# A change to a kernel

A Trainium2 kernel in raw Bass. Each change is traced through the code before it is run; then its result is given, and at the end why.

## The inputs

From the reference program:

~~~python
D_MODEL = 1024
BATCH = 1
SEQ = 128
DEPTH = 2
DEC_BATCH = 1
DEC_SEQ = 512
PAST_LEN = 128
GRID_W = 64
HEAD_DIM = 64
GQA_HEADS = 8
GQA_KV_HEADS = 2
GQA_GROUP = GQA_HEADS // GQA_KV_HEADS
GLA_HEADS = 4
GLA_DK = 64
GLA_DV = 128
GLA_RANK = 16
GLA_TAU = 16.0
GLA_CHUNK = 64
DIFF_HEADS = 4
DIFF_DV = 2 * HEAD_DIM
N_BRANCH = 3
BRANCH_W = 512
FFN_HIDDEN = ((8 * D_MODEL + 3 * 256 - 1) // (3 * 256)) * 256
ROPE_THETA = 10000.0
Q_BLOCK = 128
EPS = 1e-6
SPLIT_SIZES = (
    GQA_HEADS * HEAD_DIM, GQA_KV_HEADS * HEAD_DIM, GQA_KV_HEADS * HEAD_DIM,
    GLA_HEADS * GLA_DK, GLA_HEADS * GLA_DK, GLA_HEADS * GLA_DV, 2 * GLA_RANK, GLA_HEADS * GLA_DV,
    DIFF_HEADS * 2 * HEAD_DIM, DIFF_HEADS * 2 * HEAD_DIM, DIFF_HEADS * DIFF_DV,
    N_BRANCH * D_MODEL,
)
N_IN = sum(SPLIT_SIZES)
kernel_name = 'hybrid_diffusion_gqa_gla_diffattn_step'
~~~

The reference program's inputs, by name, type and shape:

~~~text
x_prompt: float32 [1, 128, 1024]
x_sample: float32 [1, 512, 1024]
c: float32 [1, 1024]
cache_gqa_k: float32 [1, 2, 128, 2, 64]
cache_gqa_v: float32 [1, 2, 128, 2, 64]
state_gla: float32 [1, 2, 2, 4, 64, 128]
cache_diff_k: float32 [1, 2, 128, 4, 2, 64]
cache_diff_v: float32 [1, 2, 128, 4, 128]
c_ctx: float32 [1024]
w_mod: float32 [2, 1024, 6144]
b_mod: float32 [2, 6144]
norm1: float32 [2, 1024]
norm2: float32 [2, 1024]
w_in: float32 [2, 1024, 6944]
gqa_q_norm: float32 [2, 64]
gqa_k_norm: float32 [2, 64]
gla_alpha_up: float32 [2, 2, 16, 256]
gla_alpha_bias: float32 [2, 2, 256]
gla_out_norm: float32 [2, 128]
diff_q_norm: float32 [2, 64]
diff_k_norm: float32 [2, 64]
diff_lambda: float32 [2, 4, 64]
diff_sub_norm: float32 [2, 128]
w_branch: float32 [2, 3, 512, 1024]
w_out: float32 [2, 1024, 1024]
w_ffn_in: float32 [2, 1024, 5632]
w_ffn_out: float32 [2, 2816, 1024]
~~~

## The kernel

This version passes the check below. Parts that the changes do not touch are left out, as marked.

~~~python
import math
from contextlib import ExitStack, contextmanager
import numpy as np
import concourse.bass as bass
from concourse import mybir
F32 = mybir.dt.float32
F32R = mybir.dt.float32r
I32 = mybir.dt.int32
ACT = mybir.ActivationFunctionType
ALU = mybir.AluOpType
AX = mybir.AxisListType
ds = bass.ds
P = 128
D = 1024
KT = D // P
DEPTH = 2
# ... lines 17 to 34 left out
W256 = 256
# ... lines 36 to 46 left out
        self.sem, self.base, self.local = sem, 0, 0
    def step(self, ins, by=1):
# ... lines 49 to 75 left out
class Stages:
    def __init__(self, nc, ctx):
        self.nc, self.ctx, self.sems = nc, ctx, {}
        at = self.at
# ... lines 80 to 85 left out
        x0, x1 = 110592, 110592 + 61440
        small = [x1 + 30720]
# ... lines 88 to 94 left out
        self.sel = place("sel", [P, 2])
# ... lines 96 to 107 left out
        self.modw = [at(f"modw{j}", [P, KT, W256], 61440 + (0, 8192, 32768, 40960)[j]) for j in range(4)]
        self.mrow = at("mrow", [P, 4, 512], 77824 + 8192)
        self.x_in = at("x_in", [P, TT, D], x0)
        self.x_n = at("x_n", [P, KT, T], x0 + 20480)
        self.x_sq = at("x_sq", [P, D], x0 + 57344)
        self.head_w = [at(f"head_w{j}", [P, KT, W256], x) for j, x in
                       enumerate((x0 + 40960, x0 + 49152, x1, x1 + 8192, 51200, 30720, x1 + 16384, 94208))]
        self.head_row = at("head_row", [P, 2, 512], x1 + 24576)
        self.lp = at("lp", [P, DEPTH, 4 * HD], x1 + 28672)
# ... lines 117 to 119 left out
        self.xrow = at("xrow", [P, 2, D], x0)
        self.lv = at("lv", [P, TT, BW], x0)
        self.lg = at("lg", [P, TT, BW], x0 + 10240)
        self.lT = at("lT", [P, 4, T], x0 + 20480)
        self.u_buf = [at(f"u{i}", [P, T], x0 + 30720 + 2560 * i) for i in range(8)]
        self.lr = at("lr", [P, T], x0 + 51200)
        self.g_t = [at(f"g_t{i}", [P, T], x0 + 53760 + 2560 * i) for i in range(3)]
        self.g_e = [at(f"g_e{i}", [P, T], x1 + 2560 * i) for i in range(2)]
        self.gmod = [at(f"gmod{j}", [P, KT, W256], x) for j, x in enumerate((61440, 69632, x0 + 51200))]
        self.gmrow = at("gmrow", [P, 512], x0 + 59392)
        self.g_s = [at(f"g_s{u}", [P, NCH, P], x) for u, x in enumerate((77824, 94208, 86016, 104448))]
        self.g_ker = at("g_ker", [P, 4, TT, P], x1)
        self.g_am = at("g_am", [P, 2, 2, 2, P], x1 + 10240)
        self.g_au = at("g_au", [32, 2, 256], x1 + 14336)
        self.g_cst = at("g_cst", [P, G_COLS], x1 + 16384)
        self.g_on = at("g_on", [P, P], x1 + 19968)
# ... lines 136 to 139 left out
        self.rq = at("rq", [P, 8, TT, P], x1)
        self.glr = at("glr", [P, TT, BW], x1 + 20480)
        self.kv = at("kv", [P, 11, TT + 1, P], x0)
        a = x0 + 33792
# ... lines 144 to 150 left out
        self.eT = at("eT", [P, 2, 10, P], a + 15360)
        self.a_st = at("a_st", [P, 36, 7], a + 25600)
        self.o_sq = at("o_sq", [P, 2, P], a + 26624)
        self.a_q = place("a_q", [P, 4, 16])
        self.oH = at("oH", [P, 12, T], x0, F32R)
        self.oL = at("oL", [P, 12, T], x0 + 30720, F32R)
        self.mix = at("mix", [P, KT, T], x1)
        self.gate = at("gate", [P, 2, T], x1 + 20480)
        self.gy = at("gy", [P, 2, T], x1 + 25600)
        n = x1 + 10240
        self.n_x = at("n_x", [P, 4, T], n)
        self.n_sq = at("n_sq", [P, 3, T], n + 10240)
        self.n_st = place("n_st", [P, 16])
        ring = [77824, 81920, 94208, 98304, 90112, 106496, 86016, 102400]
        self.ring_high = [at(f"ring_high{i}", [P, BLK], x, F32R) for i, x in enumerate(ring)]
        self.ring_low = [at(f"ring_low{i}", [P, BLK], x + 2048, F32R) for i, x in enumerate(ring)]
# ... lines 167 to 172 stand in the diff
        self.f_u = at("f_u", [P, 2, T], x0 + 46080)
        self.f_p, self.f_q, self.f_r, self.f_v = (at(f"f_{x}", [P, HALF], x0 + 51200 + 1280 * i) for i, x in enumerate("pqrv"))
        self.t_high = at("t_high", [P, 3, 4, HALF], x1, F32R)
        self.t_low = at("t_low", [P, 3, 4, HALF], x1 + 15360, F32R)
        self.t_sum = at("t_sum", [P, 3, 4, HALF], x1 + 15360)
        assert small[0] + 16512 <= 229344
        self.ps = ctx.enter_context(nc.psum_tensor("ps", [P, 8, 512], F32))
    def at(self, name, shape, offset, dt=F32):
        return self.nc.alloc_sbuf_tensor_at(name, shape, dt, offset=16512 + offset)
    def sem(self, name):
        if name not in self.sems:
            self.sems[name] = self.ctx.enter_context(self.nc.semaphore(name))
        return self.sems[name]
    @contextmanager
    def block(self):
        with self.nc.Block() as block:
# ... lines 189 to 196 left out
def high_part(nc, m, act, slot, loaded, used=None):
# ... lines 198 to 200 left out
    nc.scalar.activation(m.wH[:, slot, :], m.raw[:, slot, :], ACT.Copy).then_inc(m.sem("high_ready"), 1)
# ... lines 202 to 212 left out
def next_high(nc, m, act, nxt, *used):
# ... lines 214 to 216 left out
    nc.scalar.activation(m.wH[:, 0, 0:nxt[0]], m.raw[:, 0, 0:nxt[0]], ACT.Copy).then_inc(m.sem("next_high"), 1)
def next_low(engine, m, eng, nxt, to=None):
# ... lines 219 to 221 left out
def took_loads(sp, m, by=16):
    for slot in range(2):
        sp.sem_inc(m.sem(f"slab_loaded{slot}"), by)
def load_w_in(sp, m, d, L, c, slot, sem):
    sp.dma_start(m.raw[:, slot, :].rearrange("p (k c) -> p k c", k=KT), k_tiles(d["w_in"], L, c, W256)).then_inc(sem, 16)
# ... lines 227 to 242 left out
def load_merge(sp, m, d, L, dp, i, kind, sem):
    if kind == 0:
        load_w_in(sp, m, d, L, C_MG + i * D + dp * W256, 0, sem)
    else:
        sp.dma_start(m.raw[:, 1, 0:1024].rearrange("p (k c) -> p k c", k=4),
                     d["w_branch"][ds(L, 1), i, :, ds(dp * W256, W256)].rearrange("a (k p) c -> p (a k) c", p=P)
                     ).then_inc(sem, 16)
def load_ffn(sp, m, d, L, f0, f, slot, sem):
    raw = m.raw[:, slot, :].rearrange("p (k c) -> p k c", k=KT)
    for part in range(2):
        sp.dma_start(raw[:, :, part * P:(part + 1) * P], k_tiles(d["w_ffn_in"], L, f * P + f0 * P + part * FF, P)
# ... lines 254 to 264 left out
def row_tile(nc, m, slot, tt, bank):
    wh = m.wH[:, slot, :].rearrange("p (k c) -> p k c", k=KT)
    wl = m.wL[:, slot, :].rearrange("p (k c) -> p k c", k=KT)
    for k in range(KT):
        for q, (a, w) in enumerate(((m.hL, wh), (m.hH, wl), (m.hH, wh))):
            last = nc.tensor.matmul(m.ps[:, bank, 0:W256], tok(a[:, k, :], tt), w[:, k, :],
                                    start=(k == 0 and q == 0), stop=(k == KT - 1 and q == 2))
    return last
def k_tiles(w, L, c0, n):
    return w[ds(L, 1), :, ds(c0, n)].rearrange("a (k p) c -> p (a k) c", p=P)
def load_mod(sp, m, d, L, s):
    sp.dma_start(m.modw[s % 4][:, :, :], k_tiles(d["w_mod"], L, s * W256, W256)).then_inc(m.sem(f"mod_loaded{s % 4}"), 16)
def mod_slab(nc, pe, m, s, loaded, bank, at=None):
    pe.wait_ge(m.sem(f"mod_loaded{s % 4}"), 16 * loaded)
    return mod_groups(nc, m, m.modw[s % 4], bank, (s % 2) * W256 if at is None else at)
def mod_groups(nc, m, w, bank, at):
    for r in range(2):
        for g in range(4):
            last = nc.tensor.matmul(m.ps[MG * g:MG * g + MG, bank, at:at + W256], m.sc32[:, 4 * r + g, :],
                                    w[:, 4 * r + g, :], start=(r == 0), stop=(r == 1))
    return last
def mod_rows(nc, m, b, bank):
    return nc.scalar.activation(m.mrow[:, b:b + 2, :], m.ps[:, bank:bank + 2, :], ACT.Copy)
def turn_mod(nc, m, n, bank, at=0):
    for t in range(n):
        last = nc.tensor.matmul(m.ps[:, bank, at + 2 * t:at + 2 * t + 2], m.mrow[:, t // 4, (t % 4) * P:(t % 4 + 1) * P],
                                m.sel[:, :], start=True, stop=True)
    return last
def add_mod_bias(nc, m, L, bank, t, n, at=0):
    return nc.vector.tensor_tensor(m.mod[:, t:t + n, :],
                                   m.ps[:, bank, at:at + 2 * n].rearrange("p (t c) -> p t c", c=2),
                                   m.mb[:, L, t:t + n].unsqueeze(2).broadcast_to([P, n, 2]), ALU.add)
# ... lines 297 to 304 left out
        last = nc.tensor.matmul(m.ps[:, bank + col // 512, col % 512:col % 512 + P],
                                m.n_st[:, 5 + n:6 + n].broadcast_to([P, P]), m.cst[:, K_ID:K_ID + P],
                                start=True, stop=True)
# ... lines 308 to 323 left out
        last = nc.tensor.matmul(m.ps[:, 2 * pair + n, 0:HALF], m.g_au[0:32, dr, hp * P:(hp + 1) * P],
                                m.lr[0:32, n * HALF:(n + 1) * HALF], start=True, stop=True)
# ... lines 326 to 356 left out
    last = slice(CH - 1, CH) if UNITS[u][1] == 0 else slice(0, 1)
# ... lines 358 to 372 left out
    last = slice(CH - 1, CH) if UNITS[u][1] == 0 else slice(0, 1)
# ... lines 374 to 389 left out
def gla(nc, m, d, L, nxt):
# ... lines 391 to 396 left out
    with m.block() as block:
        @block.sync
        def _(sp):
            def load(j):
                sp.dma_start(m.gmod[MOD_BUF[j]][:, :, :], k_tiles(d["w_mod"], L, (8 + j) * W256, W256)
                             ).then_inc(m.sem(f"mod_loaded{MOD_BUF[j]}"), 16)
# ... lines 403 to 415 left out
            for j in (3, 4, 5):
                sp.wait_ge(m.sem("slab_used"), j - 2)
# ... lines 418 to 420 left out
            next_load(sp, m, nxt, 0, "slab_used", 4)
            for j in (6, 7):
                sp.wait_ge(m.sem("slab_used"), j - 1)
                load(j)
            next_load(sp, m, nxt, 1, "slab_used", 7)
# ... lines 426 to 436 left out
        def _(act):
            for u in range(4):
                act.wait_ge(m.sem("ke_turned"), u + 1)
                nc.scalar.activation(m.g_ker[:, u, :, :].rearrange("p t c -> p (t c)"),
                                     m.ps[:, 2 * u:2 * u + 2, :].rearrange("p b c -> p (b c)")[:, 0:T], ACT.Copy
                                     ).then_inc(m.sem("ke_rows"), 1)
            def rows(p):
                act.wait_ge(m.sem("slab_used"), 2 * p + 2)
                if p:
                    act.wait_ge(m.sem("mod_turned"), p)
                nc.scalar.activation(m.gmrow[:, :], m.ps[:, 3, :], ACT.Copy).then_inc(m.sem("mod_rows"), 1)
# ... lines 448 to 478 left out
        def _(pe):
# ... lines 480 to 538 left out
            def mod(p):
                if p:
                    pe.wait_ge(m.sem("mod_added"), p)
                for j in (2 * p, 2 * p + 1):
                    pe.wait_ge(m.sem(f"mod_loaded{MOD_BUF[j]}"), 16 * (MOD_BUF[:j + 1].count(MOD_BUF[j])))
                    mod_groups(nc, m, m.gmod[MOD_BUF[j]], 3, (j % 2) * W256).then_inc(m.sem("slab_used"), 1)
            def turn(p):
                pe.wait_ge(m.sem("mod_rows"), p + 1)
                for t in range(4):
                    last = nc.tensor.matmul(m.ps[:, 3, 2 * t:2 * t + 2], m.gmrow[:, t * P:(t + 1) * P], m.sel[:, :],
                                            start=True, stop=True)
                last.then_inc(m.sem("mod_turned"), 1)
# ... lines 551 to 568 left out
        def _(dve):
# ... lines 570 to 603 left out
            def add_mod(p):
                dve.wait_ge(m.sem("mod_turned"), p + 1)
                add_mod_bias(nc, m, L, 3, 16 + 4 * p, 4).then_inc(m.sem("mod_added"), 1)
# ... lines 607 to 647 left out
def project_attention(nc, m, d, L):
    WIDE = 512
    slabs = [(C_GQ, WIDE, 0), (C_GQ, WIDE, 1), (C_DQ, WIDE, 0), (C_DQ, WIDE, 1), (C_GK, W256, 1),
# ... lines 651 to 671 left out
    with m.block() as block:
# ... lines 673 to 702 left out
        def _(act):
# ... lines 704 to 717 left out
            act.sem_inc(m.sem("high_ready"), 1)
# ... lines 719 to 731 left out
            for s in range(n):
                if s + 1 < n:
                    high(s + 1)
                for tt in range(TT):
                    t = 5 * group[s] + tt
                    if slabs[s][2]:
                        act.wait_ge(m.sem("tile_done"), t + 1)
                        nc.scalar.activation(place(s)[:, :, tt, :],
                                             m.ps[:, t % 6, 0:slabs[s][1]].rearrange("p (b c) -> p b c", c=P),
                                             ACT.Copy).then_inc(m.sem("tile_copied"), 1)
                    if s == 4 and tt == 2:
                        squares(3)
                    for after, buf, b, tiles, stored, _ in turns.get(s, ()):
                        if after == tt:
# ... lines 746 to 748 left out
                            nc.scalar.activation(buf[:, b, 0:tiles, :].rearrange("p t c -> p (t c)"),
                                                 m.ps[:, 6:8, :].rearrange("p b c -> p (b c)")[:, 0:tiles * P], ACT.Copy,
# ... lines 751 to 759 left out
        def _(dve):
            order = Signal(m.sem("dve_order"))
            dve.sem_inc(m.sem("low_ready"), 1)
            def norm(q):
# ... lines 764 to 804 left out
            for s in range(n):
                if s + 1 < n:
                    low_part(nc, m, dve, s + 1, (s + 1) % 2)
                for q in units_at.get(s, ()):
                    norm(q)
# ... lines 810 to 833 left out
                            for t in range(tiles):
                                to = POS[t] if turn < 4 else t
                                last = nc.tensor.transpose(m.ps[:, 6 + to // 4, (to % 4) * P:(to % 4 + 1) * P],
                                                           buf[:, b, t, :], m.cst[:, K_ID:K_ID + P])
                            last.then_inc(m.sem("turned"), 1)
                            turn += 1
KEYS = [[0, 1, 2, 3, TT], [TT, 0, 1, 2, 3]]
def attention(nc, m, d, L, nxt):
    more = L + 1 < DEPTH
    steps = []
    for qt in range(CTX):
        for j in range(4):
            steps += [("gqa", qt, j), ("diff", qt, j)]
        steps.append(("ctx gqa" if qt < 2 else "ctx diff", CTX, 2 * (qt % 2)))
    S = len(steps)
    kind_of = [kind for kind, _, _ in steps]
# ... lines 850 to 856 stand in the diff
    def add_chunk(first, n, o, mod, by, turn=None):
        c = len(chunks)
        chunks.append((first, n, o, mod, by, sum(x[4] == by for x in chunks) + 1, turn))
        of_step[-1].append(c)
    for s, kind in enumerate(kind_of):
        of_step.append([])
        n, o = e_blocks[kind], s - 1 if s else None
        first = 0
        while n - first > 4 or (n - first == 4 and o is not None):
            add_chunk(first, 4, None, None, "act")
            first += 4
        add_chunk(first, n - first, o, None, "act" if kind == "diff" and s and kind_of[s - 1] == "gqa" else "dve")
        if s in mod_at:
            add_chunk(0, 0, None, mod_at[s], "act")
        if s in turn_at:
            add_chunk(0, 0, None, None, "dve", turn_at[s])
# ... lines 873 to 898 left out
    with m.block() as block:
        @block.sync
        def _(sp):
            for j, (layer, slab) in enumerate(mods):
                if j >= 4:
                    sp.wait_ge(m.sem("slab_used"), j - 3)
                load_mod(sp, m, d, layer, slab)
            for j in range(2):
                next_load(sp, m, nxt, j, "slab_used", len(mods) - 3 + j)
            next_loaded(sp, m, nxt)
        @block.tensor
        def _(pe):
# ... lines 911 to 969 left out
            for i in range(S + 2):
# ... lines 971 to 973 left out
                for c in of_step[s] if i else ():
# ... lines 975 to 986 left out
                    if turn is not None:
                        pe.wait_ge(*freed(mod_chunk[2 * turn + 1]))
                        for t in range(4):
                            last = nc.tensor.matmul(bank(c)[:, 2 * t:2 * t + 2], m.mrow[:, turn % 4, t * P:(t + 1) * P],
                                                    m.sel[:, :], start=True, stop=True)
                    if mod is not None:
                        last = mod_slab(nc, pe, m, mod, mod // 4 + 1, 6 + c % 2, 0)
                        last.then_inc(m.sem("slab_used"), 1)
# ... lines 995 to 1005 left out
        def _(act):
# ... lines 1007 to 1019 left out
            def copy(s, c):
                first, n, o, mod, by, _, _ = chunks[c]
                if mod is not None:
                    act.wait_ge(m.sem("slab_used"), mod + 1)
                    if mod >= 8:
                        act.wait_ge(m.sem("chunk_done"), done_of(turn_chunk[mod // 2 - 4]))
                    nc.scalar.activation(m.mrow[:, mod % 8 // 2, (mod % 2) * W256:(mod % 2 + 1) * W256],
                                         bank(c)[:, 0:W256], ACT.Copy).then_inc(m.sem("chunk_copied_act"), 1)
                elif by == "act":
                    act.wait_ge(m.sem("chunk_done"), done_of(c))
                    ins = nc.scalar.activation(m.eT[:, s % 2, first:first + n, :].rearrange("p t c -> p (t c)"),
                                               bank(c)[:, 0:n * P], ACT.Copy)
                    if o is not None:
                        _, qt, j = steps[o]
                        ins = nc.scalar.activation(m.rq[:, j, POS[qt], :], bank(c)[:, n * P:(n + 1) * P], ACT.Copy)
# ... lines 1035 to 1046 left out
            for i in range(S + 2):
# ... lines 1048 to 1058 left out
                if i == (35 if more else 28):
# ... lines 1060 to 1062 left out
        def _(dve):
# ... lines 1064 to 1128 left out
            for i in range(S + 2):
# ... lines 1130 to 1134 left out
                for c in of_step[s] if i else ():
                    first, n, o, mod, by, _, turn = chunks[c]
                    if by == "dve":
                        dve.wait_ge(m.sem("chunk_done"), done_of(c))
                        if turn is not None:
                            layer, slab = mods[2 * turn]
                            ins = add_mod_bias(nc, m, layer, 6 + c % 2, 2 * slab, 4)
# ... lines 1142 to 1147 left out
                if i == (36 if more else 30):
# ... lines 1149 to 1151 left out
            if more:
                order.step(affine(nc, m, dve, order, L + 1, 0))
def merge(nc, m, d, L, nxt):
# ... lines 1155 to 1157 left out
    with m.block() as block:
# ... lines 1159 to 1173 left out
        def _(act):
            act.sem_inc(m.sem("gates_ready"), 2)
            act.sem_inc(m.sem("high_ready"), 1)
            nc.scalar.activation(m.sml[:, 20:40], m.sml[:, 0:20], ACT.Sqrt, scale=1.0 / P,
                                 bias=m.cst[:, K_LAM + 4:K_LAM + 5]).then_inc(m.sem("o_std"), 1)
            def high(dp, s):
# ... lines 1180 to 1183 left out
                nc.scalar.activation(m.wH[:, slot, 0:n], m.raw[:, slot, 0:n], ACT.Copy).then_inc(m.sem("high_ready"), 1)
            for t in range(12):
                if t < 4:
                    nc.scalar.activation(m.oH[:, t, :], m.rq[:, t, :, :].rearrange("p t c -> p (t c)"), ACT.Copy
# ... lines 1188 to 1191 left out
                nc.scalar.activation(halves(m.oH[:, t, :]), m.ps[:, 2 * pair:2 * pair + 2, 0:HALF], ACT.Copy
# ... lines 1193 to 1195 left out
            def split(ks):
                for k in ks:
                    act.wait_ge(m.sem("mixed"), 4 * (k // 2 + 1))
                    nc.scalar.activation(m.hH[:, k, :], m.mix[:, k, :], ACT.Copy).then_inc(m.sem("mix_high"), 1)
            def round_(dp, first, last):
                for i in range(3):
# ... lines 1202 to 1208 left out
                    if last and i == 2:
                        act.wait_ge(m.sem("next_loaded0"), nxt[2])
                        act.wait_ge(m.sem("tile_done"), 12 * pairs + 2)
                        for b in range(4):
                            nc.scalar.activation(ring_block(m.ring_high, b, 4), block_raw(m, 0, nxt[0], b // 2, b % 2),
                                                 ACT.Copy).then_inc(m.sem("next_high"), 1)
# ... lines 1215 to 1223 left out
            for b in range(2):
                nc.scalar.activation(ring_block(m.ring_high, 4 + b, 4), block_raw(m, 1, nxt[0], 0, b), ACT.Copy
                                     ).then_inc(m.sem("next_high"), 1)
        @block.vector
        def _(dve):
            order = Signal(m.sem("dve_order"))
            dve.sem_inc(m.sem("low_ready"), 3)
            dve.sem_inc(m.sem("gated"), 2)
# ... lines 1232 to 1298 left out
        def _(pe):
            pe.sem_inc(m.sem("tile_done"), 4)
            steps = [(c, k) for c in range(2) for k in range(KT)]
            for t in range(4, 12):
# ... lines 1303 to 1316 left out
                for c, k in steps[2 * t - 8:2 * t - 6]:
                    last = transposed_tile(nc, m, 0, c * P, W256, KT, m.hH, m.hL, 0, c, [k])
# ... lines 1319 to 1321 left out
            def round_(dp, first):
                for i in range(3):
                    if not (first and i == 0):
                        pe.wait_ge(m.sem("low_ready"), dp * 6 + 2 * i + 3)
                        for c in range(2):
                            pe.wait_ge(m.sem("gates_ready"), dp * 6 + 2 * i + c + 1)
                            transposed_tile(nc, m, 0, c * P, W256, KT, m.hH, m.hL, 0, c).then_inc(m.sem("tile_done"), 1)
                    pe.wait_ge(m.sem("low_ready"), dp * 6 + 2 * i + 4)
                    for c in range(2):
                        pe.wait_ge(m.sem("gated"), dp * 6 + 2 * i + c + 1)
                        transposed_tile(nc, m, 1, c * P, W256, 4, m.oH, m.oL, 4 * i, 2 + c).then_inc(m.sem("tile_done"), 1)
# ... lines 1333 to 1397 left out
    before = {}
    for x in bank:
        old = [y for y in bank if bank[y] // 2 == bank[x] // 2 - 4]
        before[x] = max(old) if old else None
# ... lines 1402 to 1414 left out
def slab_size(slab):
    kind, _, nk, _ = slab
    return nk * (512 if kind == ROWS else W256)
def load_slab(sp, m, d, L, n, slab, sem):
    kind, f0, nk, s = slab
    to = m.slot_raw[n % 3][:, 0:slab_size(slab)].rearrange("p (k c) -> p k c", k=nk)
    if kind == COLS:
        sp.dma_start(to, k_tiles(d["w_in"], L, f0, W256)).then_inc(sem, 16)
    else:
        to = m.slot_raw[n % 3].rearrange("p (k c) -> p k c", k=4)
# ... lines 1425 to 1432 left out
def high_slab(nc, m, act, n, slab, loaded):
    size = slab_size(slab)
    act.wait_ge(m.sem(f"slab_loaded{n % 3}"), loaded)
    nc.scalar.activation(m.slot_high[n % 3][:, 0:size], m.slot_raw[n % 3][:, 0:size], ACT.Copy
# ... lines 1437 to 1462 left out
def copy_gla_tile(nc, m, act, slab, c, bank, done):
    kind, _, _, s = slab
    act.wait_ge(m.sem("tile_done"), done)
    if kind == ROWS:
        dst = m.lv if s < 2 else m.lg
        nc.scalar.activation(dst[:, c, :], m.ps[:, bank, :], ACT.Copy if s < 2 else ACT.Silu
                             ).then_inc(m.sem("tile_copied"), 1)
    else:
        nc.scalar.activation(halves(m.lr[:, :] if s == 4 else m.lT[:, s + c, :]), m.ps[:, bank:bank + 2, 0:HALF], ACT.Copy,
# ... lines 1472 to 1480 left out
def head(nc, m, d):
# ... lines 1482 to 1485 left out
    tiles, z_tiles, _, _, bank, before = number_tiles(slabs, {})
    lr_copied = tiles[1][0] + 1
    with m.block() as block:
        @block.sync
        def _(sp):
            def mod(q):
                sp.dma_start(m.head_w[q][:, :, :], k_tiles(d["w_mod"], 0, order8[q] * W256, W256)
                             ).then_inc(m.sem(f"mod_loaded{q}"), 16)
# ... lines 1494 to 1502 left out
            for n in range(1, N):
                if n == 2:
                    sp.wait_ge(m.sem("slab_used"), 8)
# ... lines 1506 to 1516 left out
        def _(pool):
            small = m.sem("small_params")
            pool.memset(m.sc32[:, :, :], 0.0).then_inc(m.sem("sc_zero"), 1)
            pool.dma_start(m.sel[:, :], d["const_sel"]).then_inc(m.sem("selector"), 16)
# ... lines 1521 to 1534 left out
        def _(act):
# ... lines 1536 to 1556 left out
            def rows(p):
                act.wait_ge(m.sem("slab_used"), 2 * p + 2)
                if p >= 2:
                    act.wait_ge(m.sem("mod_turned"), p - 1)
                nc.scalar.activation(m.head_row[:, p % 2, :], m.ps[:, 6 + p % 2, :], ACT.Copy).then_inc(m.sem("mod_rows"), 1)
            rows(0)
            high_slab(nc, m, act, 0, slabs[0], at_load[0])
            for p in range(4):
# ... lines 1565 to 1567 left out
                for k in (2 * p, 2 * p + 1):
# ... lines 1569 to 1576 left out
                    nc.scalar.activation(m.hH[:, k, :], m.x_n[:, k, :], ACT.Copy).then_inc(m.sem("h_high"), 1)
# ... lines 1578 to 1601 left out
        def _(dve):
# ... lines 1603 to 1623 left out
            for p in range(4):
                dve.wait_ge(m.sem("mod_turned"), p + 1)
# ... lines 1626 to 1651 left out
            dve.sem_inc(m.sem("small_done"), 1)
# ... lines 1653 to 1671 left out
        def _(pe):
# ... lines 1673 to 1691 left out
            def mod(p):
                if p >= 2:
                    pe.wait_ge(m.sem("mod_rows"), p - 1)
                if p == 1:
                    pe.wait_ge(m.sem("x_normed"), 1)
                for part in range(2):
                    pe.wait_ge(m.sem(f"mod_loaded{2 * p + part}"), 16)
                    mod_groups(nc, m, m.head_w[2 * p + part], 6 + p % 2, part * W256).then_inc(m.sem("slab_used"), 1)
            def turn(p):
                pe.wait_ge(m.sem("mod_rows"), p + 1)
                if p < 2:
                    pe.wait_ge(m.sem("x_normed"), KT)
                for t in range(4):
                    last = nc.tensor.matmul(m.ps[:, 4 + p % 2, 2 * t:2 * t + 2],
                                            m.head_row[:, p % 2, t * P:(t + 1) * P], m.sel[:, :], start=True, stop=True)
                last.then_inc(m.sem("mod_turned"), 1)
            def dense(p):
                for k in (2 * p, 2 * p + 1):
                    pe.wait_ge(m.sem("h_low"), k + 1)
                    for c in range(2):
                        last = slab_tile(nc, m, 0, c, W256, KT, m.hH, m.hL, c, k)
# ... lines 1713 to 1728 left out
            for n in range(1, N):
                pe.wait_ge(m.sem("w_low"), n + 1)
                for c, t in enumerate(tiles[n]):
# ... lines 1732 to 1739 left out
                    else:
                        for k in range(KT):
                            last = slab_tile(nc, m, n, c, W256, KT, m.hH, m.hL, bank[t] // 2, k)
# ... lines 1743 to 1750 left out
def tail_slabs(more):
# ... lines 1752 to 1755 left out
    return slabs + (gla_slabs() if more else [])
def load_tail_slab(sp, m, d, L, n, slab, sem):
# ... lines 1758 to 1763 left out
    to = m.raw[:, n % 2, 0:nk * W256].rearrange("p (k c) -> p k c", k=nk)
    if kind == OUT:
        sp.dma_start(to, k_tiles(d["w_out"], L, s * W256, W256)).then_inc(sem, 16)
    elif kind in (IN, SEVEN):
        for part in range(2):
            sp.dma_start(to[:, :, part * P:(part + 1) * P],
                         k_tiles(d["w_ffn_in"], L, (f0 + s) * P + part * FF, P)).then_inc(sem, 16)
    elif kind == BACK:
        sp.dma_start(to, d["w_ffn_out"][ds(L, 1), f0 * P:(f0 + nk) * P, s * W256:(s + 1) * W256].
                     rearrange("a (k p) c -> p (a k) c", p=P)).then_inc(sem, 16)
    else:
        sp.dma_start(to, k_tiles(d["w_in"], L, f0, W256)).then_inc(sem, 16)
def block_raw(m, n, slab, c, half):
# ... lines 1777 to 1779 left out
    w = m.raw[:, n % 2, 0:nk * W256].rearrange("p (k c) -> p k c", k=nk)
# ... lines 1781 to 1783 left out
class TailPlan:
    def __init__(self, slabs, norms):
        self.events, self.banks, self.waits, self.z = [], {}, {}, []
# ... lines 1787 to 1790 left out
        last = {}
        def take(key, banks, sem, count):
            self.banks[key] = banks
            self.waits[key] = [last[b] for b in banks if b in last]
            for b in banks:
                last[b] = (sem, count)
        for n, slab in enumerate(slabs):
            kind, f0, nk, s = slab
            if n in norms:
                freed += 1
                take(("norm", norms[n]), [2 * pair % 8, 2 * pair % 8 + 1], "tile_freed", freed)
# ... lines 1802 to 1808 left out
            if kind == SEVEN:
                ones += 1
                self.freed[n] = freed
                for j in range(7):
                    sem, count = ("tile_freed", freed + FREED_BY_DVE[j]) if j else ("p1_copied", ones)
# ... lines 1814 to 1818 left out
            elif kind == ROWS:
                if s % 2 == 0:
                    self.row_pair, pair = pair, pair + 3
                for c in range(TT):
                    key, bank = (n, c), (2 * self.row_pair + c) % 8
                    if s % 2 == 0:
                        self.banks[key], self.waits[key] = [bank], [last[bank]] if bank in last else []
                    else:
                        copied += 1
                        self.banks[key], self.waits[key], last[bank] = [bank], [], ("tile_copied", copied)
                self.blocks += [(n, k, 0, self.events[n][-1]) for k in range(4)]
            else:
                for c in range(tiles):
                    if kind == IN:
                        sem, count = "tile_freed", freed + 2
# ... lines 1834 to 1836 left out
                    else:
                        freed += 1
                        sem, count = "tile_freed", freed
# ... lines 1840 to 1859 left out
    def pair(self, key):
        return self.banks[key][0] // 2
# ... lines 1862 to 1867 left out
def tail(nc, m, d, L):
    more = L + 1 < DEPTH
    slabs = tail_slabs(more)
    N = len(slabs)
    norms = {4: 0}
    if more:
        norms[N - 7] = 1
    plan = TailPlan(slabs, norms)
    x_slabs = [range(4), range(N - 11, N - 7)] if more else [range(4)]
# ... lines 1877 to 1883 left out
            f_of[n] = count
            count += 1
    def n_x(j, k):
        return (m.n_x0 if k < 4 else m.n_x1)[:, k % 4, :] if j == 0 else m.n_x[:, k % 4, :]
    def used(b):
        return m.sem("tile_done"), plan.blocks[b - 8][3] + 1
    def block_source(b):
        n, c, half, _ = plan.blocks[b]
        slab = slabs[n]
        if slab[0] != SEVEN:
            return block_raw(m, n, slab, c, half), None
        if c in (A11, A12, A22):
            return block_raw(m, n, slab, int(c == A22), int(c != A11)), None
        return ring_block(m.ring_sum, b, 4), plan.sums[n] + {S3: 1, S1: 2, S2: 3, S4: 4}[c]
    with m.block() as block:
        @block.sync
# ... lines 1900 to 1905 stand in the diff
                if more and n == N - 4:
                    sp.wait_ge(m.sem("tile_done"), plan.events[N - 7][-1] + 1)
                    load_gla_params(sp, m, d, L + 1)
            if more:
                sp.wait_ge(m.sem("gla_params"), 6 * 16)
        @block.gpsimd
        def _(pool):
            order = Signal(m.sem("pool_order"))
            def norm(j):
                x, freed = m.xT, x_freed[j]
                pool.wait_ge(m.sem("tile_freed"), freed[0])
                order.step(nc.gpsimd.tensor_tensor(m.n_sq[:, 0, :], x[:, 0, :], x[:, 0, :], ALU.mult))
                for k in range(1, KT - 1):
                    pool.wait_ge(m.sem("tile_freed"), freed[k])
                    pool.wait_ge(m.sem("pool_order"), order.local)
                    order.step(nc.gpsimd.tensor_tensor(m.n_sq[:, 1, :], x[:, k, :], x[:, k, :], ALU.mult))
# ... lines 1922 to 1960 left out
            norm(0)
# ... lines 1962 to 1965 left out
            if more:
                norm(1)
                pool.wait_ge(m.sem("tile_done"), plan.events[N - 7][-1] + 1)
                zero_gla(pool, m)
                pool_gates(nc, m, pool)
        @block.scalar
        def _(act):
            def highs(event):
                for b in plan.next_blocks(event):
                    n = plan.blocks[b][0]
                    src, summed = block_source(b)
                    act.wait_ge(m.sem(f"slab_loaded{n % 2}"), plan.at_load[n])
                    if b >= 8:
                        act.wait_ge(*used(b))
                    if summed:
                        act.wait_ge(m.sem("w_summed"), summed)
                    nc.scalar.activation(ring_block(m.ring_high, b, src.shape[1], src.shape[2]), src, ACT.Copy
                                         ).then_inc(m.sem("w_high"), 1)
            def norm(j, which):
# ... lines 1985 to 1994 stand in the diff
                        for c, seg in enumerate(segments(n_x(j, k))):
                            ins = nc.scalar.activation(seg, seg, ACT.Identity, scale=m.aff[:, which, k, c:c + 1],
                                                       bias=m.mod[:, (0, 24)[which] + k, c:c + 1])
                        ins.then_inc(m.sem("shifted_act"), 1)
                        act.wait_ge(m.sem("shifted_act"), 4 * j + on_act.index(k) + 1)
                    else:
                        act.wait_ge(m.sem("shifted_dve"), 4 * j + k // 2 + 1)
                    nc.scalar.activation(m.hH[:, k, :], n_x(j, k), ACT.Copy).then_inc(m.sem("h_high"), 1)
            def g_high(f, s, j):
                act.wait_ge(m.sem("multiplied"), f + 1)
                nc.scalar.activation(m.gH[:, s, :], m.f_u[:, j, :], ACT.Copy).then_inc(m.sem("g_high"), 1)
            act.sem_inc(m.sem("w_high"), 6)
            act.wait_ge(m.sem("eps_copied"), 1)
            highs(-1)
            for n, slab in enumerate(slabs):
                kind, _, _, s = slab
                events = plan.events[n]
                if kind in (OUT, BACK):
                    highs(events[0])
                    if n + 1 in norms:
                        norm(norms[n + 1], (1, 0)[norms[n + 1]])
                    highs(events[1])
                elif kind == IN:
# ... lines 2018 to 2025 left out
                    if f == 0:
                        for i, t in enumerate((2, 0, 1)):
                            act.wait_ge(m.sem("t_summed" if i else "t3_summed"), max(i, 1))
                            nc.scalar.activation(m.t_high[:, t, :, :], m.t_sum[:, t, :, :], ACT.Copy
                                                 ).then_inc(m.sem("t_high"), 1)
                    else:
                        act.wait_ge(m.sem("tile_done"), events[1] + 1)
                        act.wait_ge(m.sem("t_summed"), 3)
                        nc.scalar.activation(m.hH[:, 0:4, HALF:T], m.n_x0[:, :, HALF:T], ACT.Copy
                                             ).then_inc(m.sem("t_high"), 1)
                elif kind == SEVEN:
                    f, j = f_of[n], f_of[n] % 2
                    for i, event in enumerate(events):
                        if i == 0:
# ... lines 2040 to 2042 left out
                            nc.scalar.activation(m.f_p[:, :], m.ps[:, plan.banks[n, 0][0], 0:HALF], ACT.Copy
# ... lines 2044 to 2049 left out
                else:
                    for c, event in enumerate(events):
                        if kind == COLS or s % 2:
                            copy_gla_tile(nc, m, act, slab, c, plan.banks[n, c][0], event + 1)
# ... lines 2054 to 2067 left out
        def _(dve):
# ... lines 2069 to 2084 left out
            def norm(j, which):
                dve.wait_ge(m.sem("std"), j + 1)
                nc.vector.reciprocal(m.n_st[:, 5:10], m.n_st[:, 0:5]).then_inc(m.sem("rstd"), 1)
                dve.wait_ge(m.sem("rstd_spread"), j + 1)
                b = plan.banks["norm", j][0]
                spread = m.ps[:, b:b + 2, :].rearrange("p b c -> p (b c)")[:, 0:T]
                for k in range(KT):
                    if j and k >= 4:
                        if k - 4 in on_pool:
                            dve.wait_ge(m.sem("h_low_pool"), 6 * j + on_pool.index(k - 4) + 1)
                        else:
                            dve.wait_ge(m.sem("h_low_dve"), 2 * j + on_dve.index(k - 4) + 1)
                    nc.vector.tensor_tensor(n_x(j, k), m.xT[:, k, :], spread, ALU.mult
                                            ).then_inc(m.sem("x_normed"), 1)
                    if k not in on_act:
                        dve.wait_ge(m.sem("x_normed"), KT * j + k + 1)
# ... lines 2101 to 2107 stand in the diff
                                        ).then_inc(m.sem("g_low"), 1)
            def product(n, i):
                return m.ps[:, plan.banks[n, i][0], 0:HALF]
            dve.sem_inc(m.sem("w_low"), 6)
            nc.vector.tensor_copy(m.n_st[:, 13:14], m.cst[:, K_LAM + 4:K_LAM + 5]).then_inc(m.sem("eps_copied"), 1)
            lows(-1)
            for n, slab in enumerate(slabs):
                kind, _, _, s = slab
                events = plan.events[n]
                if kind in (OUT, BACK):
                    for c, event in enumerate(events):
                        dve.wait_ge(m.sem("tile_done"), event + 1)
                        add_gated(nc, m, 2 * s + c, 16 if kind == OUT else 40, plan.pair((n, c)), m.sem("tile_freed"))
                        if c and n + 1 in norms:
                            norm(norms[n + 1], (1, 0)[norms[n + 1]])
                            if n == 3:
                                dve.wait_ge(m.sem("h_high"), KT)
                                dve.wait_ge(m.sem("sums_done"), 1)
                                nc.vector.tensor_tensor(m.t_sum[:, 2, :, :], m.n_x1[:, :, HALF:T], m.n_x0[:, :, HALF:T],
                                                        ALU.subtract).then_inc(m.sem("t3_summed"), 1)
# ... lines 2128 to 2133 stand in the diff
                    nc.vector.tensor_tensor(halves(m.f_u[:, j, :]), halves(m.f_a[:, j, :]),
                                            m.ps[:, 2 * pair:2 * pair + 2, 0:HALF], ALU.mult).then_inc(m.sem("multiplied"), 1)
                    dve.sem_inc(m.sem("tile_freed"), 2)
                    lows(events[0])
                    lows(events[1])
                    g_low(f, s, j)
                    if f == 0:
                        for i, t in enumerate((2, 0, 1)):
                            dve.wait_ge(m.sem("t_high"), i + 1)
                            if i:
                                dve.wait_ge(m.sem("t_summed"), i + 1)
                            nc.vector.tensor_tensor(m.t_low[:, t, :, :], m.t_sum[:, t, :, :],
                                                    m.t_high[:, t, :, :].bitcast(F32), ALU.subtract
                                                    ).then_inc(m.sem("t_low"), 1)
                    else:
                        dve.wait_ge(m.sem("t_high"), 4)
                        nc.vector.tensor_tensor(m.hL[:, 0:4, HALF:T], m.n_x0[:, :, HALF:T],
                                                m.hH[:, 0:4, HALF:T].bitcast(F32), ALU.subtract).then_inc(m.sem("t_low"), 1)
                elif kind == SEVEN:
                    f, j = f_of[n], f_of[n] % 2
                    free = m.sem("tile_freed")
                    a, u = m.f_a[:, j, :], m.f_u[:, j, :]
                    for i, event in enumerate(events):
# ... lines 2157 to 2163 left out
                        elif what == "P6":
# ... lines 2165 to 2167 left out
                            dve.sem_inc(m.sem("q_summed"), 1)
# ... lines 2169 to 2173 left out
                        elif what == "P3":
# ... lines 2175 to 2177 left out
                            dve.sem_inc(m.sem("a_summed"), 1)
# ... lines 2179 to 2194 left out
        def _(pe):
            def wait_free(key):
                for sem, count in plan.waits[key]:
                    pe.wait_ge(m.sem(sem), count)
            def half_tile(n, c, half, aH, aL, ks=None):
                nk = slabs[n][2]
                b = plan.index(n, c, half)
                pe.wait_ge(m.sem("w_low"), b + 1)
                wh, wl = ring_block(m.ring_high, b, nk // 2), ring_block(m.ring_low, b, nk // 2)
                bank = plan.banks[n, c][0]
                for kk in range(nk // 2) if ks is None else ks:
                    k = half * nk // 2 + kk
                    for q, (w, a) in enumerate(((wl, aH), (wh, aL), (wh, aH))):
                        for h in range(2):
                            last = nc.tensor.matmul(m.ps[:, bank + h, 0:HALF], w[:, kk, :],
                                                    a[:, k, h * HALF:(h + 1) * HALF],
                                                    start=(k == 0 and q == 0), stop=(k == nk - 1 and q == 2))
# ... lines 2212 to 2217 stand in the diff
                    for c in range(TT):
                        last = nc.tensor.matmul(m.ps[:, b + 1, 256 + c:257 + c], m.n_sq[:, part, c * P:(c + 1) * P],
# ... lines 2220 to 2229 stand in the diff
                    else:
                        pe.wait_ge(m.sem("h_low_dve"), 2 * j + on_dve.index(k) + 1)
                    for c in range(2):
# ... lines 2233 to 2238 stand in the diff
                        "P7": t_buf[:, 2, :, :]}[PRODUCT[i]]
            def seven(n):
                for i in range(7):
                    b = plan.first[n] + i
                    pe.wait_ge(m.sem("w_low"), b + 1)
                    if f_of[n] == 2 and i >= 2 and PRODUCT[i] != "P3":
                        pe.wait_ge(m.sem("t_low"), {"P7": 1, "P5": 2, "P6": 3, "P4": 4}[PRODUCT[i]])
                    wait_free((n, i))
                    wh, wl = ring_block(m.ring_high, b, 4), ring_block(m.ring_low, b, 4)
                    aH, aL = operand(i, m.hH, m.t_high), operand(i, m.hL, m.t_low)
                    for k in range(4):
                        for q, (w, a) in enumerate(((wl, aH), (wh, aL), (wh, aH))):
                            last = nc.tensor.matmul(m.ps[:, plan.banks[n, i][0], 0:HALF], w[:, k, :], a[:, k, :],
                                                    start=(k == 0 and q == 0), stop=(k == 3 and q == 2))
                    last.then_inc(m.sem("tile_done"), 1)
            pe.sem_inc(m.sem("tile_done"), 2)
            for n, slab in enumerate(slabs):
# ... lines 2256 to 2258 left out
                if n in norms:
                    norm(norms[n], n)
                elif kind == SEVEN:
                    seven(n)
                elif kind == ROWS:
                    b = plan.first[n]
                    pe.wait_ge(m.sem("w_low"), b + 4)
                    for c in range(TT):
                        wait_free((n, c))
                        for k in range(4):
                            wh, wl = (ring_block(buf, b + k, 1, BLK)[:, 0, :] for buf in (m.ring_high, m.ring_low))
                            for q, (a, w) in enumerate(((m.hL, wh), (m.hH, wl), (m.hH, wh))):
                                last = nc.tensor.matmul(m.ps[:, plan.banks[n, c][0], :], tok(a[:, s % 2 * 4 + k, :], c), w,
                                                        start=(s % 2 == 0 and k == 0 and q == 0),
                                                        stop=(s % 2 == 1 and k == 3 and q == 2))
                        last.then_inc(m.sem("tile_done"), 1)
                else:
                    aH, aL = (m.gH, m.gL) if kind == BACK else (m.hH, m.hL)
                    for c in range(len(plan.events[n])):
                        wait_free((n, c))
                        for half in range(2):
                            if kind == BACK and s == 0 and c == 0:
                                for kk in range(nk // 2):
                                    pe.wait_ge(m.sem("g_low"), f_of[n - nk + half * nk // 2 + kk] + 1)
                                    last = half_tile(n, c, half, aH, aL, [kk])
                            else:
                                last = half_tile(n, c, half, aH, aL)
                        last.then_inc(m.sem("tile_done"), 1)
                for u, _, _, pair in plan.z[n]:
                    wait_free(("z", u))
                    pe.wait_ge(m.sem("tile_copied"), plan.lr_copied)
                    pe.wait_ge(m.sem("gla_params"), 6 * 16)
                    gate_z(nc, m, u, pair).then_inc(m.sem("tile_done"), 1)
def last_stage(nc, m, d):
    with m.block() as block:
        @block.tensor
        def _(pe):
            for tt in range(TT):
                if tt >= 4:
# ... lines 2298 to 2324 left out
        for L in range(DEPTH):
# ... lines 2326 to 2333 left out
def constants():
# ... lines 2335 to 2338 left out
    sel = np.zeros((P, 2), np.float32)
    for c in range(2):
        sel[c::MG, c] = 1.0
# ... lines 2342 to 2359 left out
    return {"const_all": all_, "const_sel": sel, "const_lam": lam, "const_gla": g, "const_rope": rope}
# ... lines 2361 to 2377 left out
~~~

## The check

Each version is built for the chip and then run in the instruction-level simulator with its race detector on. The run must end, and the outputs must be finite and agree with the reference within bounds. A version can fail by a data race, a semaphore race, a deadlock, NaN or inf, wrong values, a read of memory that it has not written, or a refusal by the build. The simulator fills memory that was never written with NaN and refuses most reads of bytes that still belong to an earlier tile.

## Change 1, to the kernel above

~~~diff
--- before.py
+++ after.py
@@ -167,6 +167,8 @@
         self.ring_sum = [at(f"ring_sum{i}", [P, BLK], x + 2048) for i, x in enumerate(ring)]
         self.gH = at("gH", [P, 8, T], x0, F32R)
         self.gL = at("gL", [P, 8, T], x0 + 20480, F32R)
+        self.fmod = [at(f"fmod{j}", [P, KT, W256], x) for j, x in enumerate((x0, x0 + 20480, x1, x1 + 8192))]
+        self.f_row = at("f_row", [P, 2, 512], x0 + 51200)
         self.n_x0 = at("n_x0", [P, 4, T], x0 + 10240)
         self.n_x1 = at("n_x1", [P, 4, T], x0 + 30720)
         self.f_a = at("f_a", [P, 2, T], x0 + 40960)
@@ -850,7 +852,7 @@
     e_blocks = {"gqa": 10, "diff": 5, "ctx gqa": 4, "ctx diff": 2}
     o_blocks = {"gqa": 1, "diff": 1, "ctx gqa": 2, "ctx diff": 2}
     parts_of = {"gqa": 2, "diff": 1, "ctx gqa": 1, "ctx diff": 1}
-    mods = [(L, 16 + j) for j in range(8)] + ([(L + 1, j) for j in range(8)] if more else [])
+    mods = [(L, 16 + j) for j in range(4)] + ([(L + 1, j) for j in range(8)] if more else [])
     mod_at = {1 + (2 if more else 3) * j: j for j in range(len(mods))}
     turn_at = {s + 1: j // 2 for s, j in mod_at.items() if j % 2 == 1}
     chunks, of_step = [], []
@@ -1900,6 +1902,9 @@
         def _(sp):
             for j in range(2):
                 sp.sem_inc(m.sem(f"slab_loaded{j}"), 16)
+            for j in range(4):
+                sp.dma_start(m.fmod[j][:, :, :], k_tiles(d["w_mod"], L, (20 + j) * W256, W256)
+                             ).then_inc(m.sem(f"mod_loaded{j}"), 16)
             for n in range(2, N):
                 sp.wait_ge(m.sem("w_low"), plan.first[n - 1])
                 load_tail_slab(sp, m, d, L + (slabs[n][0] in (COLS, ROWS)), n, slabs[n], m.sem(f"slab_loaded{n % 2}"))
@@ -1985,10 +1990,18 @@
                 nc.scalar.activation(m.n_st[:, 12:13], m.n_st[:, 13:14], ACT.Sqrt)
                 act.wait_ge(m.sem("tile_freed"), x_freed[j][7])
                 nc.scalar.activation(m.n_sq[:, 2, :], m.xT[:, 7, :], ACT.Square).then_inc(m.sem("last_square"), 1)
+                def mod_row(p):
+                    act.wait_ge(m.sem("slab_used"), 2 * p + 2)
+                    nc.scalar.activation(m.f_row[:, p, :], m.ps[:, plan.banks[4, 0][p], :], ACT.Copy
+                                         ).then_inc(m.sem("mod_rows"), 1)
+                if j == 0:
+                    mod_row(0)
                 b = plan.banks["norm", j][1]
                 act.wait_ge(m.sem("sums_done"), j + 1)
                 nc.scalar.activation(m.n_st[:, 0:5], m.ps[:, b, 256:261], ACT.Sqrt,
                                      bias=m.cst[:, K_LAM + 4:K_LAM + 5]).then_inc(m.sem("std"), 1)
+                if j == 0:
+                    mod_row(1)
                 for k in range(KT):
                     if k in on_act:
                         act.wait_ge(m.sem("x_normed"), KT * j + k + 1)
@@ -2101,7 +2114,8 @@
                         shift(nc.vector, m, which, k, n_x(j, k)).then_inc(m.sem("shifted_dve"), 1)
                     if k - 1 in on_dve:
                         h_low(j, k - 1)
-                dve.sem_inc(m.sem("tile_freed"), 1)
+                if j:
+                    dve.sem_inc(m.sem("tile_freed"), 1)
             def g_low(f, s, j):
                 dve.wait_ge(m.sem("g_high"), f + 1)
                 nc.vector.tensor_tensor(m.gL[:, s, :], m.f_u[:, j, :], m.gH[:, s, :].bitcast(F32), ALU.subtract
@@ -2128,6 +2142,9 @@
                         lows(event)
                 elif kind == IN:
                     f, j = f_of[n], f_of[n] % 2
+                    if f == 0:
+                        dve.wait_ge(m.sem("mod_turned"), 1)
+                        add_mod_bias(nc, m, L, plan.banks["norm", 0][1], 40, 8, 264).then_inc(m.sem("tile_freed"), 1)
                     dve.wait_ge(m.sem("silu"), f + 1)
                     dve.wait_ge(m.sem("tile_done"), events[1] + 1)
                     pair = plan.pair((n, 1))
@@ -2212,6 +2229,13 @@
                 return last
             def norm(j, n):
                 b = plan.banks["norm", j][0]
+                def mods(p):
+                    for i in (2 * p, 2 * p + 1):
+                        pe.wait_ge(m.sem(f"mod_loaded{i}"), 16)
+                        mod_groups(nc, m, m.fmod[i], plan.banks[n, 0][p], i % 2 * W256).then_inc(m.sem("slab_used"), 1)
+                if j == 0:
+                    wait_free((n, 0))
+                    mods(0)
                 wait_free(("norm", j))
                 for part, ready in ((0, "squares_summed"), (2, "last_square")):
                     pe.wait_ge(m.sem(ready), j + 1)
@@ -2220,10 +2244,14 @@
                                                 m.cst[:, K_ONE:K_ONE + 1], start=(part == 0 and c == 0),
                                                 stop=(part == 2), skip_group_check=True)
                 last.then_inc(m.sem("sums_done"), 1)
+                if j == 0:
+                    mods(1)
                 pe.wait_ge(m.sem("rstd"), j + 1)
                 spread_rstd(nc, m, b, [c * P for c in range(TT)]).then_inc(m.sem("rstd_spread"), 1)
                 for c in range(2):
                     wait_free((n, c))
+                if j == 0:
+                    pe.wait_ge(m.sem("mod_rows"), 2)
                 for k in range(KT):
                     if k in on_pool:
                         pe.wait_ge(m.sem("h_low_pool"), 6 * j + on_pool.index(k) + 1)
@@ -2233,6 +2261,12 @@
                         last = half_tile(n, c, k // 4, m.hH, m.hL, [k % 4])
                         if k == KT - 1:
                             last.then_inc(m.sem("tile_done"), 1)
+                if j == 0:
+                    for t in range(8):
+                        last = nc.tensor.matmul(m.ps[:, b + 1, 264 + 2 * t:266 + 2 * t],
+                                                m.f_row[:, t // 4, t % 4 * P:(t % 4 + 1) * P], m.sel[:, :],
+                                                start=True, stop=True)
+                    last.then_inc(m.sem("mod_turned"), 1)
             def operand(i, buf, t_buf):
                 return {"P1": buf[:, 0:4, 0:HALF], "P2": buf[:, 4:8, 0:HALF], "P3": buf[:, 4:8, HALF:T],
                         "P4": buf[:, 0:4, HALF:T], "P5": t_buf[:, 0, :, :], "P6": t_buf[:, 1, :, :],
~~~

### Trace

1. The diff, hunk by hunk.
   - Stages: adds four `fmod` buffers of 8·256·4 = 8192 B per partition at x0, x0+20480, x1 and x1+8192. Adds `f_row` (4096 B) at x0+51200.
   - attention: `mods` drops (L, 20..23). It goes from 16 to 12 entries when `more`, and from 8 to 4 otherwise.
   - tail sync: four DMAs into `fmod`, on `mod_loaded0..3`.
   - tail scalar: `mod_row(0)` and `mod_row(1)` copy a bank of `plan.banks[4, 0]` to `f_row` and raise `mod_rows`.
   - tail vector: norm 0 no longer raises `tile_freed`. At IN with f == 0 an `add_mod_bias` into mod[40:48] raises it instead.
   - tail tensor: `mods(0)`, `mods(1)`, a wait on `mod_rows` 2, and a final turn of eight matmuls into bank b+1, columns 264..279.

2. Are the right numbers computed? Slab s gives mod tiles 2s and 2s+1, so slabs 20..23 give 40..47. Slab i lands at column `i % 2 * W256` of bank p = i//2, and `mod_row(p)` copies 512 columns to `f_row[:, p]`. Turn t reads `f_row[:, t // 4, t % 4 * P:...]` and writes columns 264+2t and 265+2t. t = 0 is tile 40, t = 3 the last quarter of row 0, t = 7 tile 47. `add_mod_bias(..., 40, 8, 264)` reads 264:280 and `mb[:, L, 40:48]`. Layer and index agree with `add_gated(..., 16 if kind == OUT else 40, ...)`. Nothing else printed reads 40..47 earlier: the shift uses 24+k.

3. attention with fewer mods. With `more`, j = 0..3 are slabs 16..19 and j = 4..11 are (L+1, 0..7). `load_mod` picks buffer s % 4, and `mod_slab` is given j. Does j % 4 equal s % 4? j = 0 → slab 16 → 0, j = 4 → slab 0 → 0, j = 11 → slab 7 → 3: yes. `mod // 4 + 1` counts 1, 2, 3 loads, which fits. `next_load` waits for `len(mods) - 3 + j`: 9 and 10, which are the last uses of buffers 0 (j = 8) and 1 (j = 9). Without `more` the counts are 1 and 2, the only uses of those buffers. `mod_at` and `turn_at` are prefixes of the old ones: last mod at step 23 and last turn at 24, or 10 and 11. The fixed steps 35/36 and 28/30 still lie after every turn. Pairs `mods[2 * turn]` stay inside one layer because 4 is even. The bodies at those fixed steps are left out.

4. Do the new bytes collide in SBUF? T = 640, since `halves` make 2·320.
   - fmod0 is x0..x0+8192 and `n_x0` begins at x0+10240. fmod1 ends at x0+28672 and `n_x1` begins at x0+30720.
   - `gH` and `gL` overlie fmod0 and fmod1. They are first written after `multiplied`, which follows slab 4's `tile_done`, later on the PE than all mod matmuls.
   - fmod3 ends at x1+16384, while `t_sum` begins at x1+15360: 1024 B overlap with t_sum[0]. Can t_sum[0] be written while `mods(1)` still reads? The writer is in left-out lines, but it sums normalised x. That x needs `rstd_spread`, raised by PE instructions issued after `mods(1)`, and the Trainium skill's TensorE page says matmuls complete in program order.
   - t_sum[2] begins at x1+25600, clear of fmod. `n_sq` begins at x1+20480, also clear.
   - `f_row` is x0+51200..55296, under `f_p` to `f_v`. Those first appear in SEVEN, after PE work later than the turn.

   The space grows nowhere, since all of it aliases regions already counted.

5. The DMAs start at the head of the tail's block. x0 and x1 then hold merge's `oH` and `mix`. The `mix` splits wait inside merge, and the tail begins a new block. The block's ending lines are left out, but counts such as `mod_loaded` restart at 16 in head, gla and attention alike, so the semaphores are evidently fresh per block. Each `fmod` has its own semaphore, and the PE waits for the full 16.

6. PSUM banks of `mods`. The matmuls write `plan.banks[4, 0][0]` after `wait_free((n, 0))`, which covers both banks of that tile. Norm 0 has other banks through its own `take`. Scalar reads bank [0] after `slab_used` 2 while the PE may write bank [1] or the norm's bank: different banks, so the PSUM page's collision rule is kept. `mod_row(1)` waits for 4. Before `half_tile` rewrites these banks the PE waits for `mod_rows` 2, so both reads are finished. The second slab in a bank starts with `first_mm`, which clears bits, not data, and the first group is already complete.

7. The turn in bank b+1. Earlier contents are the sums at 256..260 and the fifth spread tile at 0..127. Can vector still be reading `spread` when the turn writes the bank? The PE has waited on `h_low` for every k up to 7, each needing the normalised x of that k. k = 7 is the last `tensor_tensor` that reads `spread`. Scalar's read of 256:261 ended before `std`, which `rstd` needs. So no engine is in the bank, and columns 264..279 are all written before `mod_turned`.

8. Does moving the `tile_freed` increment starve a waiter? The count for the norm sits between the eight OUT increments and the IN `sem_inc` of 2. The new `.then_inc(m.sem("tile_freed"), 1)` comes at that very place. It now arrives only after slab 4's matmuls, so nothing before `mod_turned` may need it. In that stretch the PE waits for (4, 0) and (4, 1). Eight OUT tiles cycle four pairs, the norm takes a pair, and the two IN tiles take the next two, freed by OUT tiles. Later users of the norm's pair see the increment only after vector has read 264:280, which is what they need. Norm 1 keeps its own increment.

9. Deadlock. Vector waits for `mod_turned` ahead of `silu` and `tile_done`. It already had to wait for `events[1] + 1` there before any further `lows`, and the turn adds no wait after that tile, so no weight is newly withheld. Scalar's `mod_row(0)` needs `mods(0)`, which needs DMAs, OUT frees by vector, and nothing from scalar after `last_square`. `mod_row(1)` follows `std`. The PE's `mods(1)` comes before its wait on `rstd`, and `mod_rows` 2 needs only `mods(1)`. No cycle appears.

10. Is vector's later read of mod[40:48] ordered after its write? Program order on the Vector engine does not make it safe by itself, as the VectorE page warns. But a later PE tile in the norm's pair waits for the `tile_freed` raised by this write, and vector waits for subsequent `tile_done` counts before the BACK `add_gated`. That closes it.

11. Operands: fp32 `sc32`, `fmod`, `f_row` and `sel` appear in the same roles as head's and gla's matmuls, and writes to PSUM are fp32. `sc32`'s place and `mb`'s are left out; both serve more than one stage. Uses of `slab_used` in left-out tail lines cannot be excluded, though the printed loader waits on `w_low`.

12. Weighing: no fault stands. The riskiest new access is the turn into the norm's bank b+1, closed by the per-k `h_low` waits before it and by the moved `tile_freed` increment after it. The fmod3/t_sum overlap is second, closed by `rstd_spread`. The forecast is that the version passes, with residual risk in the left-out lines.

Verdict before the run: it passes the check (chance of passing: 83 in 100).

### Result

The version failed with a semaphore race.

~~~text
SemaphoreRace: PE (I-10959) waits for semaphore $215 tile_freed >= 9, which can be met by DVE (I-9292) (incremented it to 9) and also by DVE (I-9296) (incremented it to 11): on hardware the wait may pass after either.
~~~

## Trying a fix

The PE waits for `tile_freed` >= 9 before it reuses norm 0's pair. The eight OUT tiles count to 8. DVE I-9292, the new `add_mod_bias(..., 40, 8, 264)`, raises it to 9, and I-9296, `dve.sem_inc(m.sem("tile_freed"), 2)`, to 11. The change moved the ninth increment from a `sem_inc` to the completion of a vector instruction. Nothing between makes vector wait for that completion, so the 2 can land first and make 10 while bank b+1 is still being read. The increment of 2 is ordered neither after the PE's wait nor after the counted increment. A repair must supply the latter: vector waits for 9 directly after the add. That also completes the write of mod[40:48] before later vector work. The other new increments show no such mixture.

~~~diff
--- before.py
+++ after.py
@@ -2146,4 +2146,5 @@
                         dve.wait_ge(m.sem("mod_turned"), 1)
                         add_mod_bias(nc, m, L, plan.banks["norm", 0][1], 40, 8, 264).then_inc(m.sem("tile_freed"), 1)
+                        dve.wait_ge(m.sem("tile_freed"), 9)
                     dve.wait_ge(m.sem("silu"), f + 1)
                     dve.wait_ge(m.sem("tile_done"), events[1] + 1)
~~~

With the wait, the increment of 2 is issued only after the add has completed and counted 9, so no later increment can stand in for it. The count is 2 times 4 OUT tiles plus 1 in both layers, and all nine come from vector instructions issued earlier, so the wait cannot deadlock. Space and totals stay as they were. The remaining risk is a second fault hidden by the first, likely in left-out lines. Chance of passing: 88 in 100.

The patched version passed the check.

The pass confirms that waiting for 9 removes the race; the patched version was not run on a chip. The patch cures the fault and keeps the change. The same wait directly before `dve.sem_inc(m.sem("tile_freed"), 2)` would also do. The text before the run said that a repair "must supply the latter"; that is too strict, since an increment ordered after the PE's wait would be safe as well. That the PE's wait guards norm 0's pair, and that the OUT tiles number eight, rests partly on left-out lines.

## Why change 1 failed

The deciding rule is the PSUM page's: a sequencer operation waits only until earlier instructions are dispatched, not until they complete. That a bare `sem_inc` is one fits the message, though its lowering is not printed. Before the change, norm's increment and the IN branch's were both bare and in program order, which protected the wait.

A run on a chip could go wrong: a PE write meeting a Vector read in one bank and quadrant is a collision. Not run on a chip.

The trace in hindsight. Step 8 went wrong. It said the new increment "comes at that very place" and that later users of the norm's pair "see the increment only after vector has read 264:280". It checked the count and the place in the code, but not what each increment waits for. Adding up the later bare increment with the attached one still missing would have shown the race.

Step 10 leaned on "the `tile_freed` raised by this write", though in the failing version that wait need not mean the write is done. It cited the warning that Vector program order is not enough, yet applied it only to `mod`, not to the semaphore. Step 12 then named this increment as the closing line, and its "no fault stands" was false. Step 7's check of accesses before the turn stands; the hazard lies after it. In the patched version the claims of steps 8 and 10 about this increment hold.

To carry over. When a counted semaphore's bare increment is replaced by one attached to an engine instruction, look for any increment of the same semaphore, such as a later bare one on that engine, that is ordered neither after the wait nor after the attached increment, and test whether the wait's count is reached with the attached one still missing.
